# A change to a kernel

A Trainium2 kernel in raw Bass for eight cores. Each change is traced through the code before it is run; then its result is given, and at the end why.

## The inputs

From the reference program:

~~~python
D_MODEL = 1024
BATCH = 8
SEQ = 2048
DEPTH = 1
DEC_BATCH = 128
DEC_SEQ = 8
PAST_LEN = 16384
MIX_WIDTH = D_MODEL
A_HEADS = 4
A_HEAD_DIM = MIX_WIDTH // 2 // A_HEADS
A_WIDTH = A_HEADS * A_HEAD_DIM
B_HEADS = 4
B_HEAD_DIM = MIX_WIDTH // 2 // B_HEADS
B_WIDTH = B_HEADS * B_HEAD_DIM
IN_COLS = 4 * A_WIDTH + 4 * B_WIDTH
D_FF = ((-(-8 * D_MODEL // 3)) + 255) // 256 * 256
PLE_DIM = 256
CHUNK = 32
ROPE_BASE = 10000.0
NORM_EPS = 1e-5
DN_ALPHA = (2.0 * DEPTH) ** 0.25
DN_BETA = (8.0 * DEPTH) ** -0.25
def setup_inputs(seed: int = 0) -> dict:
    key = jax.random.key(seed)
    ks = jax.random.split(key, 24)
    nrm = lambda k, shape, scale: jax.random.normal(k, shape, jnp.float32) * scale
    return {
        "x_prompt": nrm(ks[0], (BATCH, SEQ, D_MODEL), 1.0),
        "x_sample": nrm(ks[1], (DEC_BATCH, DEC_SEQ, D_MODEL), 1.0),
        "p_prompt": nrm(ks[2], (DEPTH, BATCH, SEQ, PLE_DIM), 1.0),
        "p_sample": nrm(ks[3], (DEPTH, DEC_BATCH, DEC_SEQ, PLE_DIM), 1.0),
        "state_hgrn": nrm(ks[4], (DEPTH, DEC_BATCH, A_HEADS, A_HEAD_DIM, A_HEAD_DIM), 0.5),
        "state_ret": nrm(ks[5], (DEPTH, DEC_BATCH, B_HEADS, B_HEAD_DIM, B_HEAD_DIM), 0.5),
        "lb_logits": nrm(ks[6], (DEPTH + 1, A_WIDTH), 0.1),
        "w_in": nrm(ks[7], (DEPTH, D_MODEL, IN_COLS), D_MODEL ** -0.5),
        "a_norm_g": 1.0 + nrm(ks[8], (DEPTH, A_WIDTH), 0.01),
        "b_norm_g": 1.0 + nrm(ks[9], (DEPTH, B_WIDTH), 0.01),
        "b_norm_b": nrm(ks[10], (DEPTH, B_WIDTH), 0.01),
        "w_out": nrm(ks[11], (DEPTH, MIX_WIDTH, D_MODEL), DN_BETA * MIX_WIDTH ** -0.5),
        "ln1_g": 1.0 + nrm(ks[12], (DEPTH, D_MODEL), 0.01),
        "ln1_b": nrm(ks[13], (DEPTH, D_MODEL), 0.01),
        "w_ffn_gate": nrm(ks[14], (DEPTH, D_MODEL, D_FF), D_MODEL ** -0.5),
        "w_ffn_up": nrm(ks[15], (DEPTH, D_MODEL, D_FF), D_MODEL ** -0.5),
        "w_ffn_down": nrm(ks[16], (DEPTH, D_FF, D_MODEL), DN_BETA * D_FF ** -0.5),
        "ln2_g": 1.0 + nrm(ks[17], (DEPTH, D_MODEL), 0.01),
        "ln2_b": nrm(ks[18], (DEPTH, D_MODEL), 0.01),
        "w_ple_proj": nrm(ks[19], (DEPTH, PLE_DIM, D_MODEL), PLE_DIM ** -0.5),
        "w_ple_gate": nrm(ks[20], (DEPTH, D_MODEL, D_MODEL), D_MODEL ** -0.5),
        "b_ple_gate": nrm(ks[21], (DEPTH, D_MODEL), 0.01),
    }
~~~

## The kernel

This version passes the check below. Parts that the changes do not touch are left out, as marked.

~~~python
import collections
import contextlib
import math
import numpy as np
import concourse.bass as bass
import concourse.mybir as mybir
from concourse.bass_utils import run_bass_kernel_spmd
F32 = mybir.dt.float32
BF16 = mybir.dt.bfloat16
AF = mybir.ActivationFunctionType
ALU = mybir.AluOpType
NCORES = 8
D = 1024
DFF = 2816
NT = 17
NTOK = NT * 128
# ... lines 17 to 59 left out
SEMS = (
    "d_tab d_stg0 d_stg1 d_stg2 d_si0 d_si1 d_so0 d_so1 d_cs d_css d_kt0 d_kt1 d_kts d_nsp "
    "init0 init lbd oml consts cast_pool "
    "pe_pr ea ed pe_kv kvd pe_sc scd pe_o nrm pe_ms rln rs pe_ctr ob sq mix sbfA sbfB sta stb "
    "ln scan ex en qd kd sw rt rot lns scans exs els qs ks0 ktes kds s0b vm nrms "
# ... lines 65 to 71 stand in the diff
BTILES = [[0, 1, 2, 3], [4, 5, 6, 7], [8, 9, 10, 11], [12, 13, 14], [15, 16]]
NB = len(BTILES)
BTOK = [(b[0] * 128, len(b) * 128) for b in BTILES]
def n_chunks(G):
    return CHUNKS[G]
def weight_loads():
# ... lines 78 to 84 stand in the diff
    out += [(("wo", k), "pool") for k in range(8)]
    for G in range(NG):
        for part in ("wg", "wu"):
            out += [((part, G, kk), "pool") for kk in range(0, 8, 2)]
# ... lines 89 to 96 left out
SLOT, USES, BEFORE = [], [], []
for _n in range(len(LOADS)):
    _sl = _n % 2 if _n < MIXER_LOADS else (_n - MIXER_LOADS) % 3
    BEFORE.append(max([_k for _k in range(_n) if SLOT[_k] == _sl], default=None))
# ... lines 101 to 107 left out
def build():
    nc = bass.Bass("TRN2", target_bir_lowering=False, dynamic_dma_scratch_size=512)
    def din(name, shape, dt=F32):
        return nc.dram_tensor(name, list(shape), dt, kind="ExternalInput").ap()
    def dout(name, shape):
        return nc.dram_tensor(name, list(shape), F32, kind="ExternalOutput").ap()
# ... lines 114 to 130 left out
    def src_of(name):
        if name[0] == "x":
            return xT_d[name[1], name[2]], (2, 512)
        if name[0] == "w":
            _, p, grp, kk = name
# ... lines 136 to 153 left out
    with top:
        s = {n: top.enter_context(nc.semaphore(n)) for n in SEMS}
        def sbt(stack, name, shape, dt=F32):
            return stack.enter_context(nc.sbuf_tensor(name, list(shape), dt))
        ps = [top.enter_context(nc.psum_tensor("psb%d" % i, [128, 512], F32)) for i in range(8)]
        hT = sbt(top, "hT", [128, 8, NTOK], BF16)
# ... lines 160 to 164 left out
        def stage_in(e, name):
# ... lines 166 to 169 left out
            src = src_of(name)[0]
            dst = stage_view(name) if name[0] in ("wg", "wu", "wd") else stage[SLOT[n]][:, 0:math.prod(src.shape[1:])]
            e.dma_start(out=dst, in_=src).then_inc(s["d_stg%d" % SLOT[n]], 16)
        def stage_out(e, name, dst, factor=None):
            n = LOAD_NO[name]
            e.wait_ge(s["d_stg%d" % SLOT[n]], 16 * USES[n])
            if CAST_COUNT[name][0] == "act":
                e.activation(out=dst, in_=stage_view(name), func=AF.Copy).then_inc(s["cast_act"], 1)
            elif factor is not None:
                e.tensor_scalar(out=dst, in0=stage_view(name), scalar1=float(factor), scalar2=None, op0=ALU.mult).then_inc(
                    s["cast_" + CAST_COUNT[name][0]], 1)
            else:
                e.tensor_copy(out=dst, in_=stage_view(name)).then_inc(s["cast_" + CAST_COUNT[name][0]], 1)
# ... lines 183 to 185 left out
        phase_mixer(nc, s, ps, locals_of(
            hT=hT, stage=stage, sbt=sbt, tab_d=tab_d, sa_d=sa_d, sb_d=sb_d, nsa_s=nsa_s, nsb_s=nsb_s, nsa_p=nsa_p, nsb_p=nsb_p,
            cs_d=cs_d, css_d=css_d, stage_in=stage_in, stage_out=stage_out, wait_cast=wait_cast))
        phase_ffn(nc, s, ps, locals_of(
            hT=hT, stage=stage, sbt=sbt, x_ap=x_ap, y_ap=y_ap, pT_d=pT_d, ln1g=ln1g,
            ln1b=ln1b, ln2g=ln2g, ln2b=ln2b, bpg=bpg, stage_in=stage_in, stage_out=stage_out, wait_cast=wait_cast))
    return nc
# ... lines 193 to 229 stand in the diff
    return {w: n for n, w in enumerate(names)}
KVN = number(("kv", "skv"))
# ... lines 232 to 237 stand in the diff
    for _u in range(16):
        _g = GROUPS[pass_of(_j)][_u // 4]
        _todo = [(_j, _g, _u % 4)] + ([(_j, _g, "s")] if _j in SAMPLE_IT and _u % 4 == 3 else [])
        for _p in _todo:
            PN[_p] = len(PN)
            if _g in "vk" or (_g == "q" and _j >= 4):
                _nd += 1
                EV[_p] = ("ed", _nd)
# ... lines 246 to 250 left out
def phase_mixer(nc, s, ps, g):
    hT, stage = g.hT, g.stage
    a1 = contextlib.ExitStack()
    with a1:
# ... lines 255 to 258 left out
        TH = g.sbt(a1, "TH", [128, 4, 512]); SQ = g.sbt(a1, "SQ", [128, 4, 512])
        LF = g.sbt(a1, "LF", [128, 2, 512]); EB = g.sbt(a1, "EB", [128, 2, 512])
        SG = g.sbt(a1, "SG", [128, 4, 512])
        qT = g.sbt(a1, "qT", [128, 4, 512], BF16); kT = g.sbt(a1, "kT", [128, 4, 512], BF16)
        ktok = g.sbt(a1, "ktok", [128, 4, 4, 128], BF16)
        V = [g.sbt(a1, "v%d" % i, [128, 4, 512], BF16) for i in range(2)]
# ... lines 265 to 267 left out
        ob = [g.sbt(a1, "ob%d" % i, [128, 512]) for i in range(2)]
        rs = [g.sbt(a1, "rs%d" % i, [128, 512]) for i in range(2)]
# ... lines 270 to 272 left out
        elast = g.sbt(a1, "elast", [128, 2, 4, 4]); elS = g.sbt(a1, "elS", [128, 4, 16])
        ca = g.sbt(a1, "ca", [128, 20])
# ... lines 275 to 280 stand in the diff
            return tab[:, o:o + w]
        def hs(h):
            return slice(h * 128, (h + 1) * 128)
        def h4(ap):
            return ap.rearrange("p (h t) -> p h t", h=4)
# ... lines 286 to 288 left out
        S0 = {"A": [wq[:, i * 2048:(i + 1) * 2048].bitcast(F32) for i in range(2)],
              "B": [thf[:, i * 1024:(i + 1) * 1024] for i in range(2)]}
# ... lines 291 to 299 left out
        csS = oS[:, 0:256].rearrange("p (a t) -> p a t", a=2)
# ... lines 301 to 303 left out
            return S0b[p].rearrange("p (j h v) -> p j h v", j=2, h=4)
        def wgt(j, grp):
# ... lines 306 to 311 stand in the diff
            return float(GAM[h] ** n)
        def sp(e):
            e.dma_start(out=tab[:], in_=g.tab_d).then_inc(s["d_tab"], 16)
            def s0_load(p, i):
                if i >= 2:
                    e.wait_ge(s["d_so%d" % (i % 2)], 16 * ((4 if p == "B" else 0) + i // 2))
                src = g.sa_d if p == "A" else g.sb_d
                e.dma_start(out=S0[p][i % 2], in_=src[i]).then_inc(s["d_si%d" % (i % 2)], 16)
            def s0_store(p, i):
                e.wait_ge(s["kvd"], KVN["skv", p, i, 1] + 1)
                dst = g.nsa_s if p == "A" else g.nsb_s
                e.dma_start(out=dst[i], in_=S0[p][i % 2]).then_inc(s["d_so%d" % (i % 2)], 16)
# ... lines 324 to 362 left out
        def pe(e):
            def product(p):
                j, grp, idx = p
                n = PN[p]
                bank = ps[n % 3]
# ... lines 368 to 377 left out
                t0 = (j % 4) * 512
                if grp == "v":
                    t0 = 2048 if idx == "s" else t0 + idx * 128
# ... lines 381 to 390 left out
            def kv(w):
# ... lines 392 to 394 left out
                sem, cnt = EV[j, "v", c]
# ... lines 396 to 401 left out
            def sc(w):
# ... lines 403 to 409 left out
                for c in range(4):
                    r = e.matmul(ps[3][:, hs(c)], lhsT=kT[:, h, hs(c)], rhs=qT[:, h, hs(c)], start=True, stop=True)
                r.then_inc(s["pe_sc"], 1)
            def out(w):
# ... lines 414 to 419 stand in the diff
                for c in range(4):
                    one = b_first(j, c)
                    r = e.matmul(bank[:, hs(c)], lhsT=V[j % 2][:, c, hs(h)], rhs=scm[:, h, hs(c)], start=(c == 0),
                                 stop=one, skip_group_check=True)
                    if not one:
                        r = e.matmul(bank[:, hs(c)], lhsT=Sbf[:, (4 * j + c) % 5, hs(h)], rhs=qT[:, h, hs(c)], start=False, stop=True,
                                     skip_group_check=True)
                r.then_inc(s["pe_o"], 1)
            def center(w):
# ... lines 429 to 435 stand in the diff
                p = w[1] if w[0] == "sms" else pass_of(w[1])
# ... lines 437 to 443 stand in the diff
                        for h in range(4):
                            r = e.matmul(ps[7][:, hs(h)].rearrange("p (j t) -> p j t", t=8), lhsT=onesb[:],
                                         rhs=epsb[:, 512 + 8 * h:520 + 8 * h][:, None, :].to_broadcast([128, 16, 8]),
                                         start=False, stop=True, skip_group_check=True)
                    else:
                        r = e.matmul(h4(ps[7][:]), lhsT=onesb[:], rhs=epsb[:, hs(w[2])][:, None, :].to_broadcast([128, 4, 128]),
                                     start=False, stop=True, skip_group_check=True)
                r.then_inc(s["pe_ms"], 1)
            def sample_scores(w):
                p = w[1]
                if p == "A":
# ... lines 455 to 458 left out
                for h in range(4):
                    r = e.matmul(ps[3][:, hs(h)], lhsT=kdS[p][:, h, :], rhs=qS[:, h, :], start=True, stop=True)
                r.then_inc(s["pe_sc"], 1)
            def sample_intra(w):
# ... lines 463 to 468 stand in the diff
                    r = e.matmul(bank[:, hs(h)], lhsT=vS[:, hs(h)], rhs=scmS[p][:, h, :], start=True, stop=True)
                r.then_inc(s["pe_o"], 1)
            def sample_inter(w):
                _, p, i = w
                e.wait_ge(s["s0b"], 8 * (p == "B") + i + 1)
                e.wait_ge(s["scd"], SCN[w])
                for h in range(4):
                    for jj in range(2):
                        o = h * 16 + jj * 8
                        r = e.matmul(ps[3][:, o:o + 8], lhsT=s0bv(p)[:, jj, h, :], rhs=qS[:, h, 16 * i + 8 * jj:16 * i + 8 * jj + 8],
                                     start=True, stop=True)
                r.then_inc(s["pe_sc"], 1)
            def sample_kv(w):
                _, p, i, q = w
                if i == 0:
                    e.wait_ge(s["d_kts"], 16 * (1 + (p == "B")))
                e.wait_ge(s["vm"], 16 * (p == "B") + 2 * i + 2)
# ... lines 486 to 491 left out
            def sample_mu(w):
                e.wait_ge(s["scd"], SCN["inter", "B", 7] + 1)
                e.wait_ge(s["nrm"], ON[w] - 1)
                e.matmul(o_bank(w)[:], lhsT=tc("ones"), rhs=oS[:], start=True, stop=True).then_inc(s["pe_o"], 1)
            e.wait_ge(s["d_tab"], 16)
            e.wait_ge(s["init"], 3)
            for it in range(9):
                for u in range(16):
                    if it < 8:
                        grp = GROUPS[pass_of(it)][u // 4]
# ... lines 502 to 525 left out
        def act(e):
            def prod_wait(p):
                e.wait_ge(s["pe_pr"], PN[p] + 1)
            def tanh_f(j, idx):
                prod_wait((j, "f", idx))
                if idx == "s":
                    dst = ob[0][:]
                else:
                    dst = TH[:, idx, :]
                    if j:
                        e.wait_ge(s["kd"], 4 * (j - 1) + idx + 1)
                e.activation(out=dst, in_=ps[PN[j, "f", idx] % 3][:], func=AF.Tanh, scale=0.5).then_inc(s["ea"], 1)
            def silu_q(j, idx):
                prod_wait((j, "q", idx))
                if idx == "s":
                    dst = ob[1][:]
                else:
                    dst = SQ[:, idx, :]
                    if j:
                        e.wait_ge(s["qd"], 4 * (j - 1) + idx + 1)
                e.activation(out=dst, in_=ps[PN[j, "q", idx] % 3][:], func=AF.Silu).then_inc(s["ea"], 1)
            def silu_g(j, idx):
                prod_wait((j, "g", idx))
                if idx == "s":
                    if j == 4:
# ... lines 551 to 559 stand in the diff
                e.wait_ge(s["ea"], EV[j, "f", h][1])
                if n >= 2:
                    e.wait_ge(s["kd"], n - 1)
                e.activation(out=LF[:, n % 2, :], in_=TH[:, h, :], func=AF.Ln, scale=aH[:, h:h + 1], bias=aB[:, h:h + 1]).then_inc(s["ln"], 1)
            def exps(j, h):
                n = 4 * j + h
                e.wait_ge(s["scan"], n + 1)
                if n >= 2:
                    e.wait_ge(s["qd"], n - 1)
                e.activation(out=EB[:, n % 2, :], in_=LF[:, n % 2, :], func=AF.Exp).then_inc(s["ex"], 1)
                e.wait_ge(s["ex"], n + 1)
                e.activation(out=LF[:, n % 2, :], in_=LF[:, n % 2, :], func=AF.Exp, scale=-1.0).then_inc(s["en"], 1)
            def ln_s():
                e.wait_ge(s["ea"], EV[0, "f", "s"][1])
                for h in range(4):
                    r = e.activation(out=rs[1][:, hs(h)], in_=ob[0][:, hs(h)], func=AF.Ln, scale=aH[:, h:h + 1], bias=aB[:, h:h + 1])
                r.then_inc(s["lns"], 1)
            def exps_s():
                e.wait_ge(s["scans"], 1)
                e.activation(out=oS[:], in_=rs[1][:], func=AF.Exp).then_inc(s["exs"], 1)
                e.wait_ge(s["exs"], 1)
                e.activation(out=rs[1][:], in_=rs[1][:], func=AF.Exp, scale=-1.0).then_inc(s["exs"], 1)
            def swap(j, grp, idx):
# ... lines 583 to 589 left out
                bank = ps[PN[p] % 3]
                e.activation(out=sw[n % 2][0:64, :], in_=bank[64:128, :], func=AF.Copy)
                e.activation(out=sw[n % 2][64:128, :], in_=bank[0:64, :], func=AF.Copy).then_inc(s["sw"], 1)
            def turn_keys(j, pr):
                if j < 4:
                    e.wait_ge(s["kd"], 4 * j + 2 * pr + 2)
                else:
                    e.wait_ge(s["rot"], ROT[j, "k", 2 * pr + 1] + 1)
                if j:
                    e.wait_ge(s["pe_kv"], KVN["kv", j - 1, 3] + 1)
                e.dma_start_transpose(out=ktok[:, 2 * pr:2 * pr + 2].rearrange("p h c k -> p (h c) k"),
                                      in_=kT[:, 2 * pr:2 * pr + 2, :].rearrange("p h t -> p (h t)")).then_inc(s["d_kt%d" % pr], 16)
            def turn_sample(p):
                e.wait_ge(s["ktes"], 1 + (p == "B"))
                if p == "B":
                    e.wait_ge(s["pe_kv"], KVN["skv", "A", 7, 1] + 1)
                e.dma_start_transpose(out=kS[:], in_=kteS[p].rearrange("p h t -> p (h t)")).then_inc(s["d_kts"], 16)
            def state_copy(j, c):
# ... lines 608 to 610 left out
                e.wait_ge(s["kvd"], KVN["kv", j, c] + 1)
                e.wait_ge(s["pe_o"], ON["o", j - 1, 3] + 1)
                for h in range(4):
# ... lines 614 to 622 stand in the diff
                    else:
                        e.wait_ge(s["nrm"], ON["smu", "B"] + 1)
                    src = oS[:]
                else:
                    _, j, h = w
                    if pass_of(j) == "A":
                        e.wait_ge(s["pe_o"], ON["o", j, h] + 1)
# ... lines 630 to 680 stand in the diff
                        if u in (5, 6):
                            out_copy(j, u - 5)
                        if u in (6, 7):
                            square(("ms", j, u - 6))
                        if u in (8, 9):
                            if it == 7 and u == 8:
                                root(("sms", "B"))
                            root(("ms", j, u - 8))
                        if u in (10, 11):
                            out_copy(j, u - 8)
                        if u in (11, 12):
                            square(("ms", j, u - 9))
# ... lines 693 to 722 stand in the diff
                            swap(4, "kq"[u // 4 - 1], "s")
                        if u in (8, 10):
# ... lines 725 to 734 stand in the diff
                e.wait_ge(s["pe_pr"], PN[p] + 1)
            def v_evict(j, idx):
                prod_wait((j, "v", idx))
                bank = ps[PN[j, "v", idx] % 3]
                if idx == "s":
                    if j == 4:
                        e.wait_ge(s["vm"], 16)
                        e.wait_ge(s["pe_o"], ON["sintra", "A"] + 1)
                    dst = vS[:]
                else:
                    if j >= 2:
                        e.wait_ge(s["pe_o"], ON["o", j - 2, 3] + 1)
                    dst = V[j % 2][:, idx, :]
                if j < 4:
                    e.tensor_copy(out=dst, in_=bank[:]).then_inc(s["ed"], 1)
                else:
                    vs = tc("vss" if idx == "s" else "vs")
                    e.tensor_tensor(out=h4(dst), in0=h4(bank[:]), in1=vs[:, :, None].to_broadcast([128, 4, 128]),
                                    op=ALU.mult).then_inc(s["ed"], 1)
            def chain(w):
# ... lines 755 to 764 left out
                for h in range(4):
                    if b_first(j, c):
                        r = e.tensor_copy(out=Z[:, h, :], in_=ps[6][:, hs(h)])
                    else:
                        sc = elast[:, jp % 2, h, cp:cp + 1] if j < 4 else gdec(h, 128)
# ... lines 770 to 803 left out
                e.tensor_copy(out=oS[:], in_=o_bank(w)[:]).then_inc(s["nrm"], 1)
            def sample_add(w):
# ... lines 806 to 808 left out
                dst = h4(oS[:])[:, :, 16 * i:16 * i + 16]
# ... lines 810 to 828 left out
                e.tensor_tensor(out=oS[:], in0=oS[:], in1=o_bank(w)[:], op=ALU.subtract).then_inc(s["nrm"], 1)
# ... lines 830 to 834 left out
            def qk(j, h):
                n = 4 * j + h
                e.wait_ge(s["ex"], n + 1)
                e.wait_ge(s["ea"], EV[j, "q", h][1])
                if j:
                    e.wait_ge(s["pe_o"], ON["o", j - 1, h] + 1)
                e.tensor_copy(out=elast[:, j % 2, h, :], in_=EB[:, n % 2, 127:512:128])
                e.scalar_tensor_tensor(out=qT[:, h, :], in0=SQ[:, h, :], scalar=aN[:, h:h + 1], in1=EB[:, n % 2, :],
                                       op0=ALU.mult, op1=ALU.mult).then_inc(s["qd"], 1)
                e.wait_ge(s["en"], n + 1)
                if j:
                    e.wait_ge(s["d_kt%d" % (h // 2)], 16 * j)
                e.scalar_tensor_tensor(out=kT[:, h, :], in0=TH[:, h, :], scalar=1.0, in1=LF[:, n % 2, :],
                                       op0=ALU.subtract, op1=ALU.mult).then_inc(s["kd"], 1)
            def scan_s():
                e.wait_ge(s["lns"], 1)
                e.tensor_tensor_scan(out=rs[1][:], data0=rs[0][:], data1=rs[1][:], initial=0.0, op0=ALU.mult, op1=ALU.add).then_inc(s["scans"], 1)
            def qk_s():
                e.wait_ge(s["exs"], 1)
                e.wait_ge(s["ea"], EV[0, "q", "s"][1])
                e.tensor_copy(out=elS[:].rearrange("p h j -> p (h j)"), in_=oS[:, 7:512:8]).then_inc(s["els"], 1)
                e.tensor_tensor(out=qS[:].rearrange("p h t -> p (h t)"), in0=ob[1][:], in1=oS[:], op=ALU.mult).then_inc(s["qs"], 1)
                e.wait_ge(s["exs"], 2)
                e.scalar_tensor_tensor(out=ob[0][:], in0=ob[0][:], scalar=1.0, in1=rs[1][:], op0=ALU.subtract, op1=ALU.mult).then_inc(s["ks0"], 1)
                e.wait_ge(s["ks0"], 1)
                for h in range(4):
                    r = e.tensor_scalar(out=rs[1][:, hs(h)], in0=ob[0][:, hs(h)], scalar1=aN[:, h:h + 1], scalar2=None, op0=ALU.mult)
                r.then_inc(s["ks0"], 1)
                e.wait_ge(s["ks0"], 2)
                e.wait_ge(s["els"], 1)
                e.tensor_tensor(out=kteS["A"].rearrange("p h (j t) -> p (h j) t", t=8), in0=rs[1][:].rearrange("p (n t) -> p n t", t=8),
                                in1=elS[:].rearrange("p h j -> p (h j)")[:, :, None].to_broadcast([128, 64, 8]), op=ALU.mult).then_inc(s["ktes"], 1)
                e.tensor_copy(out=kdS["A"].rearrange("p h t -> p (h t)"), in_=rs[1][:]).then_inc(s["kds"], 1)
            def rotate(j, grp, idx):
# ... lines 869 to 871 left out
                bank = ps[PN[p] % 3]
# ... lines 873 to 883 left out
                e.tensor_tensor(out=view(T0), in0=view(bank[:]), in1=cos, op=ALU.mult).then_inc(s["ed"], 1)
                e.tensor_tensor(out=view(sw[n % 2]), in0=view(sw[n % 2]), in1=sin, op=ALU.mult).then_inc(s["rt"], 1)
                if idx == "s":
                    dst = (qS if grp == "q" else kdS["B"]).rearrange("p h t -> p (h t)")
                    if grp == "q":
                        e.wait_ge(s["pe_sc"], SCN["inter", "A", 7] + 1)
                else:
                    dst = (qT if grp == "q" else kT)[:, idx, :]
                    if grp == "q":
                        e.wait_ge(s["pe_o"], ON["o", j - 1, idx] + 1)
                    else:
                        e.wait_ge(s["pe_sc"], SCN["sc", j - 1, idx] + 1)
                        e.wait_ge(s["d_kt%d" % (idx // 2)], 16 * j)
                e.wait_ge(s["ed"], EV[p][1]); e.wait_ge(s["rt"], n + 1)
                e.tensor_tensor(out=dst, in0=T0, in1=sw[n % 2], op=ALU.add).then_inc(s["rot"], 1)
                if idx == "s" and grp == "k":
                    e.wait_ge(s["rot"], n + 1)
# ... lines 901 to 938 stand in the diff
            e.tensor_tensor(out=oml, in0=tc("l0"), in1=tc("l1"), op=ALU.subtract).then_inc(s["lbd"], 1)
            e.wait_ge(s["oml"], 1)
            e.tensor_scalar(out=aH, in0=oml, scalar1=0.5, scalar2=None, op0=ALU.mult).then_inc(s["consts"], 1)
            e.tensor_scalar(out=aB, in0=oml, scalar1=-0.5, scalar2=1.0, op0=ALU.mult, op1=ALU.add).then_inc(s["consts"], 1)
            e.tensor_scalar(out=aN, in0=oml, scalar1=-0.5, scalar2=None, op0=ALU.mult).then_inc(s["consts"], 1)
            e.wait_ge(s["consts"], 3)
            e.wait_ge(s["init"], 3)
# ... lines 946 to 954 stand in the diff
                        if it == 4 and u == 3:
                            v_evict(4, "s")
                    for w in slot_work(it, u):
                        if w[0] == "kv":
# ... lines 959 to 964 stand in the diff
                            sample_first(w)
                        elif w[0] == "inter":
                            sample_add(w)
                        elif w[0] == "skv":
# ... lines 969 to 1006 stand in the diff
                        if it == 4 and u in (8, 12):
                            rotate(4, "kq"[u // 4 - 2], "s")
        def pool(e):
            e.memset(smask[:], 1.0).then_inc(s["init0"], 1)
            e.memset(rs[0][:], 1.0).then_inc(s["init0"], 1)
            e.memset(epsc, EPS).then_inc(s["init0"], 1)
            e.wait_ge(s["init0"], 3)
            e.memset(smask[:, 0:512:128], 0.0).then_inc(s["init"], 1)
            e.memset(rs[0][:, 0:512:8], 0.0).then_inc(s["init"], 1)
            e.memset(onesb[:], 1.0).then_inc(s["init"], 1)
            def dst_of(name):
# ... lines 1018 to 1023 left out
                _, p, grp, kk = name
                return (wA if p == "A" else wB)[:, GROUPS[p].index(grp), 2 * kk:2 * kk + 2, :]
            def sample_in(p, i):
                n = 8 * (p == "B") + i
                e.wait_ge(s["d_si%d" % (i % 2)], 16 * (4 * (p == "B") + i // 2 + 1))
                if i:
                    e.wait_ge(s["pe_sc"], SCN["inter", p, i - 1] + 1)
                e.tensor_copy(out=S0b[p], in_=S0[p][i % 2]).then_inc(s["s0b"], 1)
                sem, cnt = EV[0 if p == "A" else 4, "v", "s"]
                e.wait_ge(s[sem], cnt)
                if i:
                    e.wait_ge(s["pe_kv"], KVN["skv", p, i - 1, 1] + 1)
# ... lines 1036 to 1059 left out
def phase_ffn(nc, s, ps, g):
    hT = g.hT
    st_ = contextlib.ExitStack()
    with st_:
# ... lines 1064 to 1086 left out
        def hs(h):
            return slice(h * 128, (h + 1) * 128)
# ... lines 1089 to 1159 left out
        def pe(e):
# ... lines 1161 to 1170 left out
            def gate_up(G, b, c):
                m = CH[G, b, c]
                t0, n = BTOK[b]
# ... lines 1174 to 1184 left out
                bank = u_bank(G, m)
# ... lines 1186 to 1258 left out
        def act(e):
# ... lines 1260 to 1265 left out
            def turn(n):
# ... lines 1267 to 1269 left out
                dst = hT[:, :, hs(n)] if n < NT else h2T[:]
# ... lines 1271 to 1311 left out
        def dve(e):
# ... lines 1313 to 1332 left out
            def norm(n):
                p, t = n % 2, n % NT
                if n == 0:
                    e.wait_ge(s["gsc"], 1); e.wait_ge(s["bsc"], 1)
                if n == NT:
                    e.wait_ge(s["d_gbc"], 32); e.wait_ge(s["d_bbc"], 32)
                e.scalar_tensor_tensor(out=R[:, t, :], in0=R[:, t, :], scalar=mv2[p][:, 0:1], in1=g_bc[:],
                                       op0=ALU.subtract, op1=ALU.mult).then_inc(s["lnc"], 1)
                e.wait_ge(s["rs2"], n + 1); e.wait_ge(s["lnc"], n + 1)
                e.scalar_tensor_tensor(out=R[:, t, :], in0=R[:, t, :], scalar=rs2[p][:, 0:1], in1=b_bc[:],
                                       op0=ALU.mult, op1=ALU.add).then_inc(s["lnr"], 1)
# ... lines 1344 to 1413 left out
        def pool(e):
            def root(n):
                e.wait_ge(s["t2"], n + 1)
                if n >= 2:
                    e.wait_ge(s["lnr"], n - 1)
                e.tensor_tensor(out=rs2[n % 2][:], in0=t2a[n % 2][:], in1=cm05[:, 0:1], op=ALU.pow).then_inc(s["rs2"], 1)
# ... lines 1420 to 1460 left out
_CACHE = {}
def make_in_maps(inputs):
# ... lines 1463 to 1469 stand in the diff
        x, xs = f(inputs["x_prompt"][c]), f(inputs["x_sample"][16 * c:16 * c + 16].reshape(128, D))
        states = lambda a: f(a[0, 16 * c:16 * c + 16].reshape(8, 2, 4, 128, 128).transpose(0, 3, 1, 2, 4).reshape(8, 128, 1024))
# ... lines 1472 to 1486 left out
def kernel(**inputs):
# ... lines 1488 to 1492 left out
    rs = res.results
# ... lines 1494 to 1501 left out
~~~

## The check

Each version is built for the chip and then run in the instruction-level simulator with its race detector on. The run must end, and the outputs must be finite and agree with the reference within bounds. A version can fail by a data race, a semaphore race, a deadlock, NaN or inf, wrong values, a read of memory that it has not written, or a refusal by the build. The simulator fills memory that was never written with NaN and refuses most reads of bytes that still belong to an earlier tile. The race detector takes semaphore waits and drains, with what follows from them, as order. Queue order serves between TensorE's matmuls and transposes, except in the row-tile case below; on another engine it does not order a compute instruction's write after an earlier compute instruction's read, whatever the distance. It also counts as data races, when nothing orders them, two engines on one PSUM bank and 32-partition quadrant, reads included; two matmuls from different row tiles of one tiling mode into one bank and quadrant; and two Pool instructions in which different Q7 cores both read or both write the same 16 partitions, the cores being counted from each operand's start partition. A wait on an engine's compute instruction covers its earlier compute instructions. Most reads of SBUF or PSUM bytes last written under another tensor's name are refused, padding included.

## Change 1, to the kernel above

~~~diff
--- before.py
+++ after.py
@@ -65,7 +65,7 @@
     "d_x0 d_x1 d_gbc d_bbc d_bpg d_p0 d_y0 d_t0 d_t1 "
     "pe_wo r1 st mv t2 rs2 lnc lnr hb pe_g pe_u sg act pe_dn radd gsc bsc "
     "pTb pe_gt pe_pp gadd gsig gmul y cm").split()
-GROUPS = {"A": "fqvg", "B": "vkqg"}
+GROUPS = {"A": "fqgv", "B": "vkqg"}
 NG = 6
 CHUNKS = (4, 4, 2, 4, 4, 4)
 COL0 = [128 * sum(CHUNKS[:G]) for G in range(NG)]
@@ -78,7 +78,7 @@
     out = [(("x", 0, kk), "pool") for kk in range(4)]
     out += [(("w", "A", "f", kk), "pool") for kk in range(4)]
     out.append((("xs",), "pool"))
-    out += [(("w", "A", grp, kk), "pool") for grp in "qvg" for kk in range(4)]
+    out += [(("w", "A", grp, kk), "pool") for grp in "qgv" for kk in range(4)]
     out.append((("eps",), "pool"))
     out += [(("x", b, kk), "pool") for b in (1, 2, 3) for kk in range(4)]
     out += [(("w", "B", grp, kk), "pool") for grp in "vkqg" for kk in range(4)]
@@ -193,37 +193,45 @@
 def locals_of(**kw):
     return collections.namedtuple("Phase", list(kw))(**kw)
 SAMPLE_IT = {0: "A", 4: "B"}
+SAMPLE_AT = {"A": ((1, 8), (1, 10), (1, 12), (2, 0), (2, 8), (2, 10), (3, 0), (3, 8)),
+             "B": tuple((it, u) for it in (5, 6) for u in (5, 8, 11, 14))}
 def pass_of(j):
     return "A" if j < 4 else "B"
 def slot_work(it, u):
     out = []
     j = it - 1
     if j >= 0:
-        if u < 4:
-            out += [("kv", j, u), ("sc", j, u)]
-        if it in (1, 5) and u == 3:
+        if (it, u) in ((1, 6), (5, 3)):
             out.append(("ssc", pass_of(it)))
-        if it in (1, 5) and u == 4:
+        if (it, u) in ((1, 7), (5, 4)):
             out.append(("sintra", pass_of(it)))
-        if it == 7 and u == 4:
-            out.append(("smu", "B"))
-        if it in (3, 7) and u == 6:
-            out.append(("sms", pass_of(it)))
         if pass_of(j) == "A":
-            at = {5: ("o", j, 0), 6: ("o", j, 1), 7: ("ms", j, 0), 8: ("ms", j, 1), 10: ("o", j, 2), 11: ("o", j, 3),
-                  12: ("ms", j, 2), 13: ("ms", j, 3)}
-            out += [at[u]] if u in at else []
+            if 4 <= u < 8:
+                out.append(("kv", j, u - 4))
+            if 2 <= u < 6:
+                out.append(("sc", j, u - 2))
+            if 8 <= u < 12:
+                out.append(("o", j, u - 8))
+            if (it, u) == (3, 11):
+                out.append(("sms", "A"))
+            if 12 <= u:
+                out.append(("ms", j, u - 12))
         else:
+            if u < 4:
+                out += [("kv", j, u), ("sc", j, u)]
+            if it == 7 and u == 4:
+                out.append(("smu", "B"))
+            if it == 7 and u == 6:
+                out.append(("sms", "B"))
             at = {5: [("o", j, 0)], 6: [("o", j, 1), ("ctr", j, 0)], 7: [("ctr", j, 1), ("ms", j, 0)], 8: [("ms", j, 1)],
                   10: [("o", j, 2)], 11: [("o", j, 3), ("ctr", j, 2)], 12: [("ctr", j, 3), ("ms", j, 2)], 13: [("ms", j, 3)]}
             out += at[u] if u in at else []
-        if it in (1, 2, 5, 6):
-            for q in range(4):
-                i = 4 * (it in (2, 6)) + q
-                if u == (5, 8, 11, 14)[q]:
-                    out += [("inter", pass_of(it), i), ("skv", pass_of(it), i, 0)]
-                if u == (5, 8, 11, 14)[q] + 1:
-                    out.append(("skv", pass_of(it), i, 1))
+        p = pass_of(it)
+        for i, at in enumerate(SAMPLE_AT[p]):
+            if (it, u) == at:
+                out += [("inter", p, i), ("skv", p, i, 0)]
+            if (it, u) == (at[0], at[1] + 1):
+                out.append(("skv", p, i, 1))
     return out
 def number(kinds):
     names = [w for it in range(9) for u in range(16) for w in slot_work(it, u) if w[0] in kinds]
@@ -232,6 +240,7 @@
 SCN = number(("sc", "ssc", "inter"))
 ON = number(("o", "sintra", "smu"))
 MSN = number(("ms", "sms"))
+OORDER = list(ON)
 PN, EV = {}, {}
 _na, _nd = 0, 0
 for _j in range(8):
@@ -275,6 +284,10 @@
         qS = g.sbt(a1, "qS", [128, 4, 128], BF16); kS = g.sbt(a1, "kS", [128, 4, 128], BF16)
         vS = g.sbt(a1, "vS", [128, 512], BF16)
         gS = g.sbt(a1, "gS", [128, 512]); oS = g.sbt(a1, "oS", [128, 512])
+        hB = hT[:].rearrange("p a b -> p (a b)")[:, 4 * NTOK:8 * NTOK]
+        SGS = [SG, hB[:, 0:4096].bitcast(F32).rearrange("p (h t) -> p h t", h=4)]
+        ob += [hB[:, 4096 + i * 1024:5120 + i * 1024].bitcast(F32) for i in range(2)]
+        rs += [hB[:, 6144 + i * 1024:7168 + i * 1024].bitcast(F32) for i in range(2)]
         oml, aH, aB, aN, epsc = ca[:, 0:4], ca[:, 4:8], ca[:, 8:12], ca[:, 12:16], ca[:, 16:17]
         def tc(name):
             o, w = TAB[name]
@@ -306,6 +319,14 @@
             return (wA if j < 4 else wB)[:, GROUPS[pass_of(j)].index(grp)]
         def o_bank(w):
             return ps[4 + ON[w] % 2]
+        def ob_of(w):
+            return ob[MSN[w] % depth(w)]
+        def rs_of(w):
+            return rs[MSN[w] % depth(w)]
+        def depth(w):
+            return 4 if (w[1] if w[0] == "sms" else pass_of(w[1])) == "A" else 2
+        def sg_of(j):
+            return SGS[j % 2] if j < 4 else SG
         def b_first(j, c):
             return c == 0 and j in (0, 4)
         def gdec(h, n):
@@ -414,6 +435,9 @@
                 _, j, h = w
                 if ON[w] >= 2:
                     e.wait_ge(s["nrm"], ON[w] - 1)
+                    last = OORDER[ON[w] - 2]
+                    if last[0] == "o":
+                        e.wait_ge(s["sq"], MSN["ms", last[1], last[2]] + 1)
                 e.wait_ge(s["scd"], SCN["sc", j, h] + 1)
                 e.wait_ge(s["sbf" + pass_of(j)], 4 * (j % 4) + 3)
                 bank = o_bank(w)
@@ -429,7 +453,7 @@
                 _, j, h = w
                 e.wait_ge(s["ob"], 4 * (j - 4) + h + 1)
                 bank = o_bank(("o", j, h))
-                e.matmul(bank[:], lhsT=tc("ones"), rhs=ob[MSN["ms", j, h] % 2][:], start=False, stop=True,
+                e.matmul(bank[:], lhsT=tc("ones"), rhs=ob_of(("ms", j, h))[:], start=False, stop=True,
                          skip_group_check=True).then_inc(s["pe_ctr"], 1)
             def means(w):
                 n = MSN[w]
@@ -437,7 +461,7 @@
                 e.wait_ge(s["sq"], n + 1)
                 if n:
                     e.wait_ge(s["rln"], n)
-                r = e.matmul(ps[7][:], lhsT=tc("ones"), rhs=ob[n % 2][:], start=True, stop=(p == "A"),
+                r = e.matmul(ps[7][:], lhsT=tc("ones"), rhs=ob_of(w)[:], start=True, stop=(p == "A"),
                              skip_group_check=(p == "B"))
                 if p == "B":
                     if w[0] == "sms":
@@ -463,6 +487,8 @@
                 p = w[1]
                 if ON[w] >= 2:
                     e.wait_ge(s["nrm"], ON[w] - 1)
+                    last = OORDER[ON[w] - 2]
+                    e.wait_ge(s["sq"], MSN["ms", last[1], last[2]] + 1)
                 e.wait_ge(s["scd"], SCN["ssc", p] + 1)
                 bank = o_bank(w)
                 for h in range(4):
@@ -551,9 +577,10 @@
                         e.wait_ge(s["mix"], MSN["sms", "A"] + 1)
                     dst = gS[:]
                 else:
-                    if j:
-                        e.wait_ge(s["mix"], MSN["ms", j - 1, idx] + 1)
-                    dst = SG[:, idx, :]
+                    back = 2 if j <= 4 else 1
+                    if j >= back:
+                        e.wait_ge(s["mix"], MSN["ms", j - back, idx] + 1)
+                    dst = sg_of(j)[:, idx, :]
                 e.activation(out=dst, in_=ps[PN[j, "g", idx] % 3][:], func=AF.Silu).then_inc(s["ea"], 1)
             def ln_f(j, h):
                 n = 4 * j + h
@@ -614,9 +641,9 @@
                     r = e.activation(out=Sbf[:, n % 5, hs(h)], in_=Z[:, h, :], func=AF.Copy, scale=gdec(h, 128))
                 r.then_inc(s["sbfB"], 1)
             def square(w):
-                n = MSN[w]
-                if n >= 2:
-                    e.wait_ge(s["pe_ms"], n - 1)
+                n, d = MSN[w], depth(w)
+                if n >= d:
+                    e.wait_ge(s["pe_ms"], n - d + 1)
                 if w[0] == "sms":
                     if w[1] == "A":
                         e.wait_ge(s["scd"], SCN["inter", "A", 7] + 1)
@@ -630,51 +657,51 @@
                     else:
                         e.wait_ge(s["pe_ctr"], 4 * (j - 4) + h + 1)
                     src = o_bank(("o", j, h))[:]
-                e.activation(out=ob[n % 2][:], in_=src, func=AF.Square).then_inc(s["sq"], 1)
+                e.activation(out=ob_of(w)[:], in_=src, func=AF.Square).then_inc(s["sq"], 1)
             def out_copy(j, h):
                 n = MSN["ms", j, h]
                 e.wait_ge(s["pe_o"], ON["o", j, h] + 1)
                 if n >= 2:
                     e.wait_ge(s["pe_ms"], n - 1)
-                e.activation(out=ob[n % 2][:], in_=o_bank(("o", j, h))[:], func=AF.Copy, scale=-1.0).then_inc(s["ob"], 1)
+                e.activation(out=ob_of(("ms", j, h))[:], in_=o_bank(("o", j, h))[:], func=AF.Copy, scale=-1.0).then_inc(s["ob"], 1)
             def root(w):
                 n = MSN[w]
                 p = w[1] if w[0] == "sms" else pass_of(w[1])
                 e.wait_ge(s["pe_ms"], n + 1)
-                if n >= 2:
-                    e.wait_ge(s["mix"], n - 1)
-                e.activation(out=rs[n % 2][:], in_=ps[7][:], func=AF.Ln, bias=epsc if p == "A" else 0.0).then_inc(s["rln"], 1)
+                if n >= depth(w):
+                    e.wait_ge(s["mix"], n - depth(w) + 1)
+                r = rs_of(w)
+                e.activation(out=r[:], in_=ps[7][:], func=AF.Ln, bias=epsc if p == "A" else 0.0).then_inc(s["rln"], 1)
                 e.wait_ge(s["rln"], n + 1)
-                e.activation(out=rs[n % 2][:], in_=rs[n % 2][:], func=AF.Exp, scale=-0.5).then_inc(s["rs"], 1)
+                e.activation(out=r[:], in_=r[:], func=AF.Exp, scale=-0.5).then_inc(s["rs"], 1)
             e.wait_ge(s["lbd"], 1)
             e.activation(out=oml, in_=oml, func=AF.Sigmoid, scale=-1.0).then_inc(s["oml"], 1)
             e.wait_ge(s["consts"], 3)
             for it in range(9):
                 j = it - 1
                 for u in range(16):
+                    if 1 <= it < 5 and u == 0:
+                        exps(j, 3)
+                        if j:
+                            root(("ms", j - 1, 3))
+                        if it == 1:
+                            ln_s()
+                    if 1 <= it < 5 and u == 1:
+                        turn_keys(j, 1)
+                        if it == 1:
+                            exps_s()
+                            turn_sample("A")
                     if it < 4:
-                        if u < 4:
-                            tanh_f(it, u)
-                        if 4 <= u < 8:
-                            silu_q(it, u - 4)
-                        if it == 0 and u == 3:
-                            tanh_f(0, "s")
-                        if it == 0 and u == 7:
-                            silu_q(0, "s")
-                    if it in (3, 7) and u == 5:
-                        square(("sms", pass_of(it)))
-                    if 0 <= j < 4:
-                        if u in (6, 7):
-                            square(("ms", j, u - 6))
-                        if u == 8:
-                            if it == 3:
-                                root(("sms", "A"))
-                            root(("ms", j, 0))
-                            root(("ms", j, 1))
-                        if u in (11, 12):
-                            square(("ms", j, u - 9))
-                        if u in (13, 14):
-                            root(("ms", j, u - 11))
+                        if u < 12:
+                            (tanh_f, silu_q, silu_g)[u // 4](it, u % 4)
+                        if it == 0 and u in (3, 7, 11):
+                            (tanh_f, silu_q, silu_g)[u // 4](0, "s")
+                    if (it, u) == (3, 10):
+                        square(("sms", "A"))
+                    if (it, u) == (7, 5):
+                        square(("sms", "B"))
+                    if 0 <= j < 4 and 8 <= u < 12:
+                        square(("ms", j, u - 8))
                     if j >= 4:
                         if u < 4:
                             state_copy(j, u)
@@ -693,30 +720,25 @@
                         if u in (13, 14):
                             root(("ms", j, u - 11))
                     if it < 4:
-                        if u == 8:
+                        if u == 12:
                             ln_f(it, 0)
                             ln_f(it, 1)
-                        if u == 9:
+                            if it == 3:
+                                root(("sms", "A"))
+                        if u == 13:
                             exps(it, 0)
                             ln_f(it, 2)
-                        if u == 10:
+                        if u == 14:
                             exps(it, 1)
                             ln_f(it, 3)
-                        if u == 11:
+                        if u == 15:
                             exps(it, 2)
-                        if u == 12:
-                            exps(it, 3)
-                            if it == 0:
-                                ln_s()
-                        if u == 13:
                             turn_keys(it, 0)
-                            if it == 0:
-                                exps_s()
-                        if u == 15:
-                            turn_keys(it, 1)
-                            if it == 0:
-                                turn_sample("A")
-                    elif it < 8:
+                    if 0 <= j < 4 and u in (13, 14, 15):
+                        root(("ms", j, u - 13))
+                    if it == 4 and u == 15:
+                        root(("ms", 3, 3))
+                    if 4 <= it < 8:
                         if 4 <= u < 12:
                             swap(it, "kq"[u // 4 - 1], u % 4)
                         if it == 4 and u in (7, 11):
@@ -725,10 +747,10 @@
                             turn_keys(it, u // 2 - 4)
                         if it == 4 and u == 12:
                             turn_sample("B")
-                if it < 8:
+                if 4 <= it < 8:
                     for idx in range(4):
                         silu_g(it, idx)
-                    if it in SAMPLE_IT:
+                    if it == 4:
                         silu_g(it, "s")
         def dve(e):
             def prod_wait(p):
@@ -901,38 +923,44 @@
                     for h in range(4):
                         r = e.tensor_scalar(out=kteS["B"][:, h, :], in0=kdS["B"][:, h, :], scalar1=gdec(h, 8), scalar2=None, op0=ALU.mult)
                     r.then_inc(s["ktes"], 1)
+            def gate(j, h):
+                e.wait_ge(s["pe_o"], ON["o", j, h] + 1)
+                e.wait_ge(s["ea"], EV[j, "g", h][1])
+                e.scalar_tensor_tensor(out=sg_of(j)[:, h, :], in0=o_bank(("o", j, h))[:], scalar=tc("ag")[:, h:h + 1], in1=sg_of(j)[:, h, :],
+                                       op0=ALU.mult, op1=ALU.mult).then_inc(s["nrm"], 1)
             def norm(w):
                 n = MSN[w]
                 _, j, h = w
-                bank = o_bank(("o", j, h))
-                gn = tc("ag" if j < 4 else "bg")
+                r = rs_of(w)
+                t0 = (j % 4) * 512
                 e.wait_ge(s["rs"], n + 1)
-                e.scalar_tensor_tensor(out=rs[n % 2][:], in0=bank[:], scalar=gn[:, h:h + 1], in1=rs[n % 2][:],
-                                       op0=ALU.mult, op1=ALU.mult).then_inc(s["nrm"], 1)
-                e.wait_ge(s["nrm"], ON["o", j, h] + 1)
-                e.wait_ge(s["ea"], EV[j, "g", h][1])
-                t0 = (j % 4) * 512
                 if j < 4:
-                    e.tensor_tensor(out=hT[:, h, t0:t0 + 512], in0=rs[n % 2][:], in1=SG[:, h, :], op=ALU.mult).then_inc(s["mix"], 1)
-                else:
-                    e.scalar_tensor_tensor(out=hT[:, 4 + h, t0:t0 + 512], in0=rs[n % 2][:], scalar=tc("bb")[:, h:h + 1], in1=SG[:, h, :],
+                    e.wait_ge(s["nrm"], ON["o", j, h] + 1)
+                    e.tensor_tensor(out=hT[:, h, t0:t0 + 512], in0=sg_of(j)[:, h, :], in1=r[:], op=ALU.mult).then_inc(s["mix"], 1)
+                else:
+                    e.scalar_tensor_tensor(out=r[:], in0=o_bank(("o", j, h))[:], scalar=tc("bg")[:, h:h + 1], in1=r[:],
+                                           op0=ALU.mult, op1=ALU.mult).then_inc(s["nrm"], 1)
+                    e.wait_ge(s["nrm"], ON["o", j, h] + 1)
+                    e.wait_ge(s["ea"], EV[j, "g", h][1])
+                    e.scalar_tensor_tensor(out=hT[:, 4 + h, t0:t0 + 512], in0=r[:], scalar=tc("bb")[:, h:h + 1], in1=SG[:, h, :],
                                            op0=ALU.add, op1=ALU.mult).then_inc(s["mix"], 1)
             def norm_s(p):
                 n = MSN["sms", p]
+                r_s = rs_of(("sms", p))
                 gn = tc("ag" if p == "A" else "bg")
                 e.wait_ge(s["rs"], n + 1)
                 for h in range(4):
-                    r = e.scalar_tensor_tensor(out=rs[n % 2][:, hs(h)], in0=oS[:, hs(h)], scalar=gn[:, h:h + 1], in1=rs[n % 2][:, hs(h)],
+                    r = e.scalar_tensor_tensor(out=r_s[:, hs(h)], in0=oS[:, hs(h)], scalar=gn[:, h:h + 1], in1=r_s[:, hs(h)],
                                                op0=ALU.mult, op1=ALU.mult)
                 r.then_inc(s["nrms"], 1)
                 e.wait_ge(s["nrms"], 1 + (p == "B"))
                 if p == "A":
                     e.wait_ge(s["ea"], EV[0, "g", "s"][1])
-                    e.tensor_tensor(out=hT[:, 0:4, 2048:2176], in0=h4(rs[n % 2][:]), in1=h4(gS[:]), op=ALU.mult).then_inc(s["mix"], 1)
+                    e.tensor_tensor(out=hT[:, 0:4, 2048:2176], in0=h4(r_s[:]), in1=h4(gS[:]), op=ALU.mult).then_inc(s["mix"], 1)
                 else:
                     e.wait_ge(s["ea"], EV[4, "g", "s"][1])
                     for h in range(4):
-                        r = e.scalar_tensor_tensor(out=hT[:, 4 + h, 2048:2176], in0=rs[n % 2][:, hs(h)], scalar=tc("bb")[:, h:h + 1],
+                        r = e.scalar_tensor_tensor(out=hT[:, 4 + h, 2048:2176], in0=r_s[:, hs(h)], scalar=tc("bb")[:, h:h + 1],
                                                    in1=gS[:, hs(h)], op0=ALU.add, op1=ALU.mult)
                     r.then_inc(s["mix"], 1)
             e.wait_ge(s["d_tab"], 16)
@@ -946,9 +974,19 @@
             for it in range(9):
                 j = it - 1
                 for u in range(16):
-                    if it < 4 and 8 <= u < 12:
-                        v_evict(it, u - 8)
-                        if it == 0 and u == 11:
+                    if 1 <= it < 5 and u == 0:
+                        qk(j, 3)
+                        if j:
+                            norm(("ms", j - 1, 2))
+                    if 1 <= it < 5 and u == 1:
+                        if j:
+                            norm(("ms", j - 1, 3))
+                        if it == 1:
+                            scan_s()
+                            qk_s()
+                    if it < 4 and 12 <= u:
+                        v_evict(it, u - 12)
+                        if it == 0 and u == 15:
                             v_evict(0, "s")
                     if 4 <= it < 8 and u < 4:
                         v_evict(it, u)
@@ -959,6 +997,8 @@
                             chain(w)
                         elif w[0] == "sc":
                             mask(w)
+                        elif w[0] == "o" and j < 4:
+                            gate(j, w[2])
                         elif w[0] == "ssc":
                             sample_mask(w)
                         elif w[0] == "sintra":
@@ -969,38 +1009,30 @@
                             sample_state(w)
                         elif w[0] == "smu":
                             sample_center(w)
-                    if it in (3, 7) and u == 8:
+                    if (it, u) in ((3, 13), (7, 8)):
                         norm_s(pass_of(it))
-                    if 0 <= j < 4:
-                        if u in (8, 9):
-                            norm(("ms", j, u - 8))
-                        if u == 13:
-                            norm(("ms", j, 2))
-                        if u == 15:
-                            norm(("ms", j, 3))
+                    if 0 <= j < 4 and u in (14, 15):
+                        norm(("ms", j, u - 14))
+                    if it == 4 and u == 15:
+                        norm(("ms", 3, 2))
+                        norm(("ms", 3, 3))
                     if j >= 4:
                         if u in (9, 10):
                             norm(("ms", j, u - 9))
                         if u in (14, 15):
                             norm(("ms", j, u - 12))
                     if it < 4:
-                        if u == 9:
+                        if u == 12:
                             scan(it, 0)
                             scan(it, 1)
-                        if u == 10:
+                        if u == 13:
                             qk(it, 0)
                             scan(it, 2)
-                        if u == 11:
+                        if u == 14:
                             qk(it, 1)
                             scan(it, 3)
-                        if u == 12:
+                        if u == 15:
                             qk(it, 2)
-                        if u == 13:
-                            qk(it, 3)
-                            if it == 0:
-                                scan_s()
-                        if u == 14 and it == 0:
-                            qk_s()
                     elif it < 8:
                         if 5 <= u < 13:
                             rotate(it, "kq"[(u - 1) // 4 - 1], (u - 1) % 4)
@@ -1463,7 +1495,7 @@
     tab, eps, cs, css = host_tables(inputs)
     f = lambda a: np.ascontiguousarray(np.asarray(a, dtype=np.float32))
     w_in = f(inputs["w_in"][0])
-    cols = [1, 0, 2, 3, 6, 5, 4, 7]
+    cols = [1, 0, 3, 2, 6, 5, 4, 7]
     wl = np.stack([w_in[:, 512 * c:512 * c + 512].reshape(4, 2, 128, 512).transpose(0, 2, 1, 3).reshape(4, 128, 1024) for c in cols], 0)
     maps = []
     for c in range(NCORES):
~~~

### Trace

1. The hunks in order.
   - `GROUPS["A"]`, the load list and `cols` move g ahead of v.
   - `SAMPLE_AT` and `slot_work` are reworked for pass A. kv now sits at u 4..7, sc at 2..5, o at 8..11 and ms at 12..15. Sample work spreads over its 1 to 3.
   - `OORDER` is added.
   - `hB` views hT[:, 4:8, :] and gives `SGS[1]`, ob[2..3] and rs[2..3]. Helpers `ob_of`, `rs_of`, `depth`, `sg_of` are added.
   - `out` and `sample_intra` gain a wait on `sq`. `center` and `means` use `ob_of`.
   - `silu_g` alternates its buffer. `square` and `root` take depth 4 in pass A.
   - The ACT and DVE schedules move.
   - A new DVE `gate` reads banks ps[4]/ps[5], and `norm` splits for pass A.

2. Column order. `cols` goes from [1,0,2,3,...] to [1,0,3,2,...], matching `"fqgv"`. PN and EV are derived from GROUPS, so product numbers follow the new order. Product index 2 at u 8..11 is g, evicted by `silu_g`; index 3 at u 12..15 is v, evicted by `v_evict(it, u - 12)`. Consistent.

3. Space and names of `hB`. It spans 4*2176 = 8704 bf16 columns. SGS[1] takes 0:4096, ob[2..3] 4096:6144, rs[2..3] 6144:8192, which fits. All are views of hT, so no bytes pass to another tensor's name. SGS[1], ob[2..3] and rs[2..3] are written by ACT (`silu_g`, `square`, `root`) before they are read.

4. Does pass B overwrite `hB` too early? MSN gives it=1 n=0..3, it=2 n=4..7, it=3 sms n=8 then 9..12, it=4 n=13..16, and ("ms",4,0) n=17. `norm(4,0)` writes row 4, columns 0:512, after rs>=18; `root` n=17 had waited for mix>=16, which covers SGS[1] h=0 (mix 14). `norm(4,1)` writes row 5, i.e. hB 2176:2688, inside SGS[1] h=2 (mix 16); root n=18 waits mix>=17. Row 6 overlaps ob[2], whose means preceded these roots. Row 7 overlaps rs[2], read by n=14 (mix 15). Ordered through ACT's wait on `mix`.

5. Sample scratch. `tanh_f(0,"s")` writes ob[0] and `silu_q(0,"s")` writes ob[1]; `qk_s` reads both on DVE at it=1, u=1. square(0,0) overwrites ob[0] at u=8 after pe_o of o(0,0). That `out` waits for scd of sc(0,0), a mask DVE issues at u=2 after `qk_s`. Since a wait on an engine's compute instruction covers its earlier compute instructions, the write is ordered.

6. Numbering of sms A. ACT at it=3 squares ms(2,0) at u=8 and ms(2,1) at u=9, then sms at u=10 ahead of ms(2,2). MSN puts sms first (n=8), so increments 9, 10, 11, 12 belong to ms(2,0), ms(2,1), sms, ms(2,2). Could `means(sms)`, waiting only sq>=9, read ob[0] before sms is squared? In `slot_work`, u=11 lists o(2,3) before sms. o(2,3) has ON=12, so `last` is o(2,1) with MSN 10, and `out` waits sq>=11, the sms increment. If PE takes the work in list order (its loop body is left out), the means is covered. The later means wait 10, 11, 12, 13 and are covered too.

7. Progress through the ACT/DVE/PE loops, middle trip. `exps(it,0)` needs scan at DVE u=12; `qk(it,0)` at u=13 needs that exp; `ln_f(it,2)` needs that kd. means(j,3) needs rln from root(j,2) at ACT u=15, which follows turn_keys(it,0), which needs qk(it,1) at DVE u=14. root(j,3) is at the next it's u=0 after exps(it,3), whose scan is at DVE u=14. No cycle shows in the printed lines. At it=4, `turn_keys(3,1)` at u=1 waits kd>=16, so ACT's later swaps follow the last qk.

8. The o bank. Who reads ps[4 + ON % 2] in pass A? ACT does, in `square`: `e.wait_ge(s["pe_o"], ON["o", j, h] + 1)` and then `src = o_bank(("o", j, h))[:]`. DVE does, in `gate`: `e.wait_ge(s["pe_o"], ON["o", j, h] + 1)`, `e.wait_ge(s["ea"], EV[j, "g", h][1])`, then `in0=o_bank(("o", j, h))[:]`. Before the change the DVE read was in `norm`, behind `e.wait_ge(s["rs"], n + 1)`, and rs came after means, which came after sq. That order has gone from pass A.

9. Is there another order between the two? First trip: it=1, u=8, o(0,0), ON=1, bank ps[5].
   - `square(("ms",0,0))` has n=0 and depth 4, so no pe_ms wait; it waits pe_o>=2.
   - `gate(0,0)` waits pe_o>=2 and the ea count of silu_g(0,0), an ACT instruction from it=0 that precedes the square.
   - The gate never waits on sq, and the square never waits on nrm.
   - The PE increment they share cannot order one after the other: that `out` had ON=1, hence no nrm wait at all.

10. Middle and last trips. o(1,2), ON=7, bank ps[5]: the `out` waited nrm>=6 and the sq of o(1,0), both about earlier o tiles. The two readers again start on the same pe_o>=8. For o(3,3), ON=16, bank ps[4], it is the same. The new sq wait in `out` protects the next PE write into the bank, not these two readers from each other.

11. Is reading together allowed? The Trainium skill's PSUM page says two engines on one bank and quadrant collide, reads against reads included, and ScalarE-read with VectorE-read was measured to raise the error. Both operands here are all 128 partitions by 512 fp32, the whole bank in all four quadrants. The check also counts reads as a data race.

12. Operand legality of `gate`. It has one PSUM tensor input, an SBUF scalar and an SBUF tensor, with output to SBUF on VectorE: legal. The in-place output on `sg_of(j)[:, h, :]` is the same range as in1, and `norm` waits nrm>=ON+1 before reading it.

13. Weighing. Reuse of `hB`, the sms count and the schedule close as far as printed. The unordered pair `square`/`gate` on ps[4]/ps[5] is there for all sixteen pass-A tiles on every schedule, first at it=1. The race detector is expected to report ACT and DVE on one PSUM bank before any values are compared.

Verdict before the run: it fails with a data race (chance of passing: 4 in 100).

### Result

The version failed with a data race.

~~~text
PsumBankConflict: PSUM bank conflict (core 0): DVE READ(psb5) and the earlier Activation READ(psb5) both use PSUM bank 5, partitions 0-31, and nothing orders them: the earlier instruction is Activation instruction #47 and engine DVE is only synchronized with Activation instructions through #43.
Prior Instruction I-2797 : ACT Activation out=[dt.float32@ob0_set:[[512, 128], [1, 512]]] in=[dt.float32@psb5_set:[[512, 128], [1, 512]], 0, 1, 0] func=ActivationFunctionType.Square  update:S[sq]++1
Current Instruction I-3729 : DVE TensorScalarPtr out=[dt.float32@SG_set:[[2048, 128], [1, 512]]] in=[dt.float32@psb5_set:[[512, 128], [1, 512]], dt.float32@tabs_set+408:[[428, 128], [1, 1]], dt.float32@SG_set:[[2048, 128], [1, 512]]] op0=AluOpType.mult reverse0=False op1=AluOpType.mult reverse1=False apply_transpose=False is_tensor_scalar_addr=False is_scalar_tensor_tensor=True is_tensor_tensor_scan=False negate_second_output=False  update:S[nrm]++1
~~~

## Trying a fix

Steps 8 to 10 found this fault. The message's Activation #47 is `square` writing `ob0`; the DVE instruction is `gate` writing `SG`. Both read psb5, and DVE is ordered only through Activation #43. `gate` must wait on `sq`; the bank, `ea` and `nrm` stay unchanged.

~~~diff
--- before.py
+++ after.py
@@ -925,4 +925,5 @@
                     r.then_inc(s["ktes"], 1)
             def gate(j, h):
+                e.wait_ge(s["sq"], MSN["ms", j, h] + 1)
                 e.wait_ge(s["pe_o"], ON["o", j, h] + 1)
                 e.wait_ge(s["ea"], EV[j, "g", h][1])
~~~

Every pass-A `gate` now follows its tile's square. In it=3 the sample number comes early: tile (2,0) waits for `sq` 10, the square of (2,1), and (2,1) waits for 11, the sample square. That square needs `sample_add` from DVE u=8, already behind `gate(2,0)`, so no cycle shows. The left-out Pool and SP orders remain a risk, since sample work moved and a later fault may have been hidden. Chance of passing: 66 in 100.

The patched version deadlocked.

~~~text
DeadlockException: Deadlock detected!
simulate(): machine quiescent with 5 timeline(s) still parked — deadlock:
  Core 0: ACT waits for DVE, DVE waits for PE, PE waits for ACT.
  Core 0: ACT is stuck at I-2822 (EventSemaphore, just before kernel.py:590): kd (Sem145) is 4 and must be >= 5. DVE I-3809 (TensorScalarPtr, kernel.py:869) would add 1, but comes 14 instructions after I-3795, where DVE is stuck; 11 more instructions would add to it.
  Core 0: DVE is stuck at I-3795 (EventSemaphore, just before kernel.py:844): pe_kv (Sem123) is 9 and must be >= 10. PE I-595 (Matmult, kernel.py:515) would add 1, but comes 5 instructions after I-590, where PE is stuck; 54 more instructions would add to it.
[cut]
~~~

### A second try, on top of the first

The bank conflict is gone; a deadlock it hid now shows, in it=1. ACT's `kd` 5 is `ln_f(1,2)` at u=13. DVE's `pe_kv` 10 is `("skv","A",2,1)`, ahead of `qk(1,0)` at u=13. PE's own wait is cut, but likely `means(0,1)`, listed before that skv, awaiting `rln` 1 from `root(0,0)`, which ACT places behind `ln_f(1,2)`. The moved ACT `root` line set it off, so the roots go ahead of the exponentials. A second placement has the same slip: in it=4, `root(3,3)` needs the means of PE u=15. The product of g 3 likely comes before it there and reuses the bank of g 0, emptied by a `silu_g` that ACT issues only after that root. `root(3,3)` therefore goes behind those.

~~~diff
--- before.py
+++ after.py
@@ -720,4 +720,6 @@
                         if u in (13, 14):
                             root(("ms", j, u - 11))
+                    if 0 <= j < 4 and u in (13, 14, 15):
+                        root(("ms", j, u - 13))
                     if it < 4:
                         if u == 12:
@@ -735,8 +737,4 @@
                             exps(it, 2)
                             turn_keys(it, 0)
-                    if 0 <= j < 4 and u in (13, 14, 15):
-                        root(("ms", j, u - 13))
-                    if it == 4 and u == 15:
-                        root(("ms", 3, 3))
                     if 4 <= it < 8:
                         if 4 <= u < 12:
@@ -753,4 +751,5 @@
                     if it == 4:
                         silu_g(it, "s")
+                        root(("ms", 3, 3))
         def dve(e):
             def prod_wait(p):
~~~

At u=13 `root(0,0)` needs only the means of PE u=12, so it frees `means(0,1)`, the skv and then `qk(1,0)`. In it=4 all gate banks are emptied before `root(3,3)`; `norm(3,3)` merely waits longer. The `rln` and `mix` numbering keeps its order. The left-out Pool and SP waits for later x blocks, weights and sample states stay the main risk, as nothing past it=1 has run yet. Chance of passing: 68 in 100.

The patched version passed the check.

The run confirms that the roots' new places, with the `sq` wait in `gate`, end the race and the deadlock; the patched version was not run on a chip. Both faults are cured, and reading the bank in parallel is given up. PE's wait and the product's place were guessed at left-out lines, and no run tested the it=4 hunk alone. For tiles (2,0) and (2,1), `sq` asks for one square more than needed.

## Why change 1 failed

Two engines that read one PSUM bank and quadrant need an order, reads included, as the Trainium skill's PSUM page says. The passing kernel had it: its DVE read waited for `rs`, which follows the means and so `sq`. With the wait in `gate`, `nrm` implies the square, so the `sq` waits in `out` and `sample_intra` could go.

The second fault has its own rule: work that one engine's queue places ahead of an instruction must not need anything that comes behind it. Before the change a sample product already stood behind a means at it=1, u=8, but there ACT issued both roots ahead of that slot's two `ln_f`. The change put a sample product behind a means at u=13, and the root that this means needs behind an `ln_f` that needs DVE's later `qk`. Moving the root forward breaks that ring.

A chip would be harmed by the first fault where the reads overlap: the page measured ScalarE and VectorE reads colliding, with wrong data and an error status. It would hang on the second.

The trace in hindsight. The forecast was right about the first failure. Steps 8 to 10 decided it and hold: the shared `pe_o` wait, with neither `nrm` nor `sq` between the two readers, and step 9 named the very first pair that was reported. Step 7 missed the second fault. It followed `exps`, `qk` and `root` but left the sample work out, so its "No cycle shows in the printed lines" did not see the ring at it=1, u=13, which the run after the first try met. Nor did it follow `root(3,3)` at it=4, u=15 against the `silu_g` calls behind it, which the second try took for a further likely ring. Step 6 rested on a left-out PE line ("If PE takes the work in list order"). Step 13's "all sixteen pass-A tiles" is shown by the failing run for one tile only. The reuse of `hB` in steps 3 and 4 was not tested by the failures; the patched version, which keeps it, passed the check.

To carry over. When a PSUM read moves off a late wait onto the producer's own count, list every other engine that reads that bank on the same count, and look for an order between the readers, by a wait of one on the other's completion or through a third engine. When schedules move as well, follow the waits slot by slot through each engine's queue, side work included.
